# A change to a kernel

A Trainium2 kernel in raw Bass. Each change is traced through the code before it is run; then its result is given, and at the end why.

## The inputs

From the reference program:

~~~python
D_MODEL = 1024
BATCH = 1
SEQ = 256
DEPTH = 2
D_FF = 2816
D_MIX = D_MODEL
POOL_CH = D_MIX // 2
POOL_WINDOWS = (2, 4, 8, 16)
POOL_GROUPS = len(POOL_WINDOWS)
POOL_GC = POOL_CH // POOL_GROUPS
CONV_CH = D_MIX - POOL_CH
CONV_WIDTH = 31
AB_IN = POOL_CH + 2 * CONV_CH
SGU_CH = D_MIX
SGU_HEADS = 8
SGU_HC = SGU_CH // SGU_HEADS
CHUNK = 128
N_EVEN = (DEPTH + 1) // 2
N_ODD = DEPTH // 2
EPS = 1e-6
kernel_name = "hybrid_pool_conv_sgu_macaron"
_drawn_inputs = setup_inputs
def setup_inputs(seed: int = 0) -> dict:
    key = jax.random.key(seed)
    ks = iter(jax.random.split(key, 32))
    def nrm(shape, scale):
        return jax.random.normal(next(ks), shape, jnp.float32) * scale
    def gain(shape):
        return 1.0 + nrm(shape, 0.05)
    return {
        "x": nrm((BATCH, SEQ, D_MODEL), 1.0),
        "ffn1_norm": gain((DEPTH, D_MODEL)),
        "ffn1_w_in": nrm((DEPTH, D_MODEL, 2 * D_FF), D_MODEL ** -0.5),
        "ffn1_w_out": nrm((DEPTH, D_FF, D_MODEL), D_FF ** -0.5),
        "mix_norm": gain((DEPTH, D_MODEL)),
        "ffn2_norm": gain((DEPTH, D_MODEL)),
        "ffn2_w_in": nrm((DEPTH, D_MODEL, 2 * D_FF), D_MODEL ** -0.5),
        "ffn2_w_out": nrm((DEPTH, D_FF, D_MODEL), D_FF ** -0.5),
        "ab_w_in": nrm((N_EVEN, D_MODEL, AB_IN), D_MODEL ** -0.5),
        "pool_w": nrm((N_EVEN, POOL_GROUPS, POOL_GC, POOL_GC), POOL_GC ** -0.5),
        "pool_b": nrm((N_EVEN, POOL_GROUPS, POOL_GC), 0.02),
        "pool_scale": 0.5 + nrm((N_EVEN, POOL_CH), 0.05),
        "conv_w": nrm((N_EVEN, CONV_WIDTH, CONV_CH), CONV_WIDTH ** -0.5),
        "conv_b": nrm((N_EVEN, CONV_CH), 0.02),
        "conv_ln_g": gain((N_EVEN, CONV_CH)),
        "conv_ln_b": nrm((N_EVEN, CONV_CH), 0.02),
        "ab_w_out": nrm((N_EVEN, D_MIX, D_MODEL), D_MIX ** -0.5),
        "sgu_w_in": nrm((N_ODD, D_MODEL, 2 * SGU_CH), D_MODEL ** -0.5),
        "sgu_ln_g": gain((N_ODD, SGU_CH)),
        "sgu_ln_b": nrm((N_ODD, SGU_CH), 0.02),
        "sgu_w": nrm((N_ODD, SGU_HEADS, CHUNK, CHUNK), CHUNK ** -0.5),
        "sgu_b": 1.0 + nrm((N_ODD, SGU_HEADS, CHUNK), 0.05),
        "sgu_w_out": nrm((N_ODD, SGU_CH, D_MODEL), SGU_CH ** -0.5),
        "final_norm": gain((D_MODEL,)),
    }
def setup_inputs(seed=0):
    import zlib
    import numpy as np
    out = dict(_drawn_inputs(seed))
    spreads = {}
    factors = {'pool_b': 7.805,
     'conv_b': 3.172,
     'conv_ln_b': 6.462,
     'sgu_ln_g': 3.727,
     'sgu_ln_b': 8.0,
     'sgu_b': 3.485}
    for name, (base, spread) in spreads.items():
        noise = np.random.default_rng([zlib.crc32(name.encode()), seed]).standard_normal(out[name].shape)
        drawn = base * np.exp(spread * noise) if base else spread * noise
        out[name] = __import__('jax').numpy.asarray(drawn.astype(out[name].dtype))
    for name, factor in factors.items():
        out[name] = (out[name] * factor).astype(out[name].dtype)
    return out
~~~

## The kernel

This version passes the check below. Parts that the changes do not touch are left out, as marked.

~~~python
from contextlib import ExitStack
import concourse.bass as bass
from concourse import mybir
ALU = mybir.AluOpType
ACT = mybir.ActivationFunctionType
F32 = mybir.dt.float32
F32R = mybir.dt.float32r
I32 = mybir.dt.int32
P = 128
EPS = 1e-6
POOL_WINDOWS = (2, 4, 8, 16)
WARM_UP = 4
SLAB = 2048
WIDTH = 256
WIDE = 512
RAW = 3
RING = 6
def at(count, per, i):
    return count if i is None else i * per + count
def hybrid_trunk(nc, x, ffn1_norm, ffn1_w_in, ffn1_w_out, mix_norm, ffn2_norm, ffn2_w_in, ffn2_w_out,
                 ab_w_in, pool_w, pool_b, pool_scale, conv_w, conv_b, conv_ln_g, conv_ln_b, ab_w_out,
                 sgu_w_in, sgu_ln_g, sgu_ln_b, sgu_w, sgu_b, sgu_w_out, final_norm, out):
    _, T, D = x.shape
    TT = T // P
    KD = D // P
    FF = ffn1_w_out.shape[1]
    STEPS = FF // WIDTH
    POOL_CH = pool_scale.shape[1]
    CONV_CH = conv_b.shape[1]
    TAPS = conv_w.shape[1]
    CT = CONV_CH // P
    G = len(POOL_WINDOWS)
    HEADS = sgu_w.shape[1]
    HALF = D // 2
    assert TT == 2 and KD * WIDTH == SLAB and 2 * D == SLAB and STEPS == 11
    assert ffn1_norm.shape[0] == 2 and POOL_CH == G * P and CT == 4 and HEADS == 8 and G == 4
    FFN_SLABS, MIX0_SLABS, MIX1_SLABS = 3 * STEPS, 10, 12
    stages = [("ffn", ffn1_w_in[0], ffn1_w_out[0], ffn1_norm[0]), ("mix0", None, None, mix_norm[0]),
              ("ffn", ffn2_w_in[0], ffn2_w_out[0], ffn2_norm[0]),
              ("ffn", ffn1_w_in[1], ffn1_w_out[1], ffn1_norm[1]), ("mix1", None, None, mix_norm[1]),
              ("ffn", ffn2_w_in[1], ffn2_w_out[1], ffn2_norm[1])]
    gains = [s[3] for s in stages] + [final_norm]
    slabs_of = {"ffn": FFN_SLABS, "mix0": MIX0_SLABS, "mix1": MIX1_SLABS}
    banks_of = {"ffn": STEPS, "mix0": 4, "mix1": 4}
    units_of = {"ffn": STEPS, "mix0": 2, "mix1": 2}
    gated_of = {"ffn": 2 * STEPS, "mix0": 2, "mix1": 0}
    base, fill0, ffn0, unit0, gated0 = [0], [0], [0], [0], [0]
    for kind, *_ in stages:
        base.append(base[-1] + slabs_of[kind])
        fill0.append(fill0[-1] + banks_of[kind])
        ffn0.append(ffn0[-1] + (STEPS if kind == "ffn" else 0))
        unit0.append(unit0[-1] + units_of[kind])
        gated0.append(gated0[-1] + gated_of[kind])
    TOTAL = base[-1]
    order = []
    for k, (kind, *_) in enumerate(stages):
        order += [("norm", k, t, h) for t in range(TT) for h in ((0, 1) if k else (1,))]
        if kind == "mix0":
# ... lines 59 to 66 left out
    with ExitStack() as ctx:
        def sb(name, shape, dt=F32):
            return ctx.enter_context(nc.sbuf_tensor(name, shape, dt))
        def sem(name):
            return ctx.enter_context(nc.semaphore(name))
# ... lines 72 to 75 left out
        xs = sb("xs", [P, TT, D])
# ... lines 77 to 99 left out
        ROOTS = 2 * (len(stages) + 1) + 2
        CONSTS = 11
        ga = ctx.enter_context(nc.psum_tensor("ga", [P, 2, T], F32))
        ub = ctx.enter_context(nc.psum_tensor("ub", [P, 2, T], F32))
        row = [b[:, :, :].rearrange("p a b -> p (a b)") for b in (ga, ub)]
        acc = [[ctx.enter_context(nc.psum_tensor(f"acc{t}{h}", [P, HALF], F32)) for h in range(2)]
               for t in range(TT)]
        tp = [ctx.enter_context(nc.psum_tensor(f"tp{b}", [P, 512], F32)) for b in range(2)]
        LEAD = TAPS - 1
        o = 0
        def space(n, rows=P):
            nonlocal o
            o += n
            assert o <= scratch.shape[1]
            return scratch[0:rows, o - n:o]
# ... lines 115 to 127 left out
        EARLY, PE_TAPS, SEEDS = 10, 21, 8
        PAIRS = (TAPS - SEEDS - 1) // 2
# ... lines 130 to 142 left out
        DIAGS = 2 * KD
        gain_rows = xs[0:KD, 1, HALF:HALF + P]
        def gain_count(k):
            return 16 * (k // 2 + k % 2)
        TURNS = STEPS - 1
        Q = 32
        blocks = xs[:, 0, 0:WIDE].rearrange("p (b c t j) -> p b c t j", b=4, c=2, t=TT)
        block_rows = xs[:, 0, 0:WIDE].rearrange("p (b f) -> p b f", b=4)
        turn_rows = xs[:, 1, 0:WIDE].rearrange("p (a f) -> p a f", a=4)
        turn = xs[:, 1, 0:WIDE].rearrange("p (a m j) -> p m a j", a=4, m=2 * TT)
        def by_quarters(tile, slot):
            return tile[:, 2 * slot:2 * slot + 2, :].rearrange("p c (t a j) -> p (c t) a j", t=TT, a=4)
        def tap_diag(m):
            m %= DIAGS
            if m < 2:
                return spare[:, m * P:(m + 1) * P]
            return (xs if m < KD else gain)[:, 1, m % KD * P:(m % KD + 1) * P]
# ... lines 160 to 185 left out
        gated = sem("gated")
        blocks_ready = sem("blocks_ready")
        turn_landed = sem("turn_landed")
        hidden_full = sem("hidden_full")
        ga_free = sem("ga_free")
# ... lines 191 to 198 left out
        ms_ready = sem("ms_ready")
# ... lines 200 to 231 left out
        def _(sp):
            def load(n, dst, src, i=None):
                if n >= RAW or i is not None:
                    sp.wait_ge(lo_split, at(n - RAW + 1, RING, i))
                for a in range(2):
                    sp.dma_start(dst(raw[:, n % RAW, :])[a], src[a]).then_inc(raw_landed[n % RAW], 16)
            def whole(slab, width):
                both = slab.rearrange("p (c n) -> p c n", n=width)
                k = SLAB // width // 2
                return both[:, 0:k], both[:, k:2 * k]
            def load_in(n, w, o, i=None):
                src = in_view(w)[:, :, o:o + WIDTH]
                load(n, lambda slab: whole(slab, WIDTH), (src[:, 0:KD // 2], src[:, KD // 2:]), i)
            def load_out(n, w, c, i=None):
                src = out_view(w)[:, c, :]
                load(n, lambda slab: whole(slab, D), (src[:, 0:1], src[:, 1:2]), i)
            def load_rows(n, w, half, o, i=None):
                src = in_view(w)[:, 4 * half:4 * half + 4]
                def columns(slab):
                    both = slab.rearrange("p (c n) -> p c n", n=WIDE)
                    return both[:, :, 0:WIDTH], both[:, :, WIDTH:]
                load(n, columns, [src[:, :, c] for c in o], i)
            def gain_load(k):
                if k >= 3:
                    sp.wait_ge(xs_ready, 4 * (k - 2))
                if k == 3:
                    sp.wait_ge(slab_used, base[2])
                sp.dma_start(gain[:, k % 2, :], gains[k].rearrange("(a d) -> a d", a=1).broadcast_to([P, D]))\
                    .then_inc(gain_landed[k % 2], 16)
            def in_view(w):
                return w.rearrange("(c p) n -> p c n", p=P)
            def out_view(w):
                return w.rearrange("(c p) n -> p c n", p=P)
            def pair(o, other, i=None):
                if i is None:
                    return slice(o, o + WIDTH), slice(o + other, o + other + WIDTH)
                return bass.ds(i * (2 * WIDTH) + o, WIDTH), bass.ds(i * (2 * WIDTH) + (o + other), WIDTH)
            def load_x(t, h):
                c = slice(h * HALF, (h + 1) * HALF)
                sp.dma_start(xres[:, t, c], x[0, t * P:(t + 1) * P, c]).then_inc(x_landed[t][h], 16)
            def load_quarters(n, w, half, o):
                src = in_view(w)[:, 4 * half:4 * half + 4]
                slab = raw[:, n, :].rearrange("p (c n) -> p c n", n=WIDE)
                for a, landed in ((0, early_landed[n]), (2, raw_landed[n])):
                    for j, c in enumerate(o):
                        sp.dma_start(slab[:, a:a + 2, j * WIDTH:(j + 1) * WIDTH], src[:, a:a + 2, c])\
                            .then_inc(landed, 16)
            for k, (kind, w_in, w_out, _) in enumerate(stages):
                b = base[k]
                if kind == "ffn":
                    if k == 0:
                        load_x(0, 0)
                        load_quarters(0, w_in, 0, pair(0, FF))
                        load_x(1, 0)
                        load_x(0, 1)
                        load_x(1, 1)
                        load_quarters(1, w_in, 1, pair(0, FF))
                    else:
                        load_rows(b, w_in, 0, pair(0, FF))
                        load_rows(b + 1, w_in, 1, pair(0, FF))
                    def turn(i, run):
                        for j in range(2):
                            n, s = b + 2 + 3 * j, 1 + j
                            for a in range(2):
                                load_rows(n + a, w_in, a, pair(s * WIDTH, FF, i), run)
                            load_out(n + 2, w_out, bass.ds(i * 4 + 2 * (s - 1), 2), run)
                    turn(0, None)
                    if k == 0:
                        sp.dma_start(pw, pool_w[0].rearrange("g c d -> c g d")).then_inc(mix0_landed, 16)
                        sp.dma_start(tap_rows, conv_w[0]).then_inc(mix0_landed, 16)
                        rows = [pool_b[0], pool_scale[0].rearrange("(c p) -> c p", p=P),
                                conv_b[0].rearrange("(c p) -> c p", p=P),
                                conv_ln_g[0].rearrange("(c p) -> c p", p=P),
                                conv_ln_b[0].rearrange("(c p) -> c p", p=P)]
                        for r, src in enumerate(rows):
                            sp.dma_start(col_rows[r * CT:(r + 1) * CT, :], src).then_inc(mix0_landed, 16)
                    with sp.Fori(1, (STEPS - 3) // 2) as i:
                        turn(i, i)
                    if k == 2:
                        sp.wait_ge(slab_used, base[2])
                        sp.dma_start(ln_g, sgu_ln_g[0].rearrange("(a d) -> a d", a=1).broadcast_to([P, D]))\
                            .then_inc(mix1_landed, 16)
                        sp.dma_start(ln_b, sgu_ln_b[0].rearrange("(a d) -> a d", a=1).broadcast_to([P, D]))\
                            .then_inc(mix1_landed, 16)
                        sp.dma_start(scratch[:, 4096:4096 + HEADS * P],
                                     sgu_b[0].rearrange("(a h) s -> a (h s)", a=1).broadcast_to([P, HEADS * P]))\
                            .then_inc(mix1_landed, 16)
                    n = b + 2 + 3 * (STEPS - 3)
                    for s in (STEPS - 2, STEPS - 1):
                        for a in range(2):
                            load_rows(n + a, w_in, a, pair(s * WIDTH, FF))
                        n += 2
                    for s in range(STEPS - 3, STEPS):
                        load_out(n, w_out, slice(2 * s, 2 * s + 2))
                        n += 1
                elif kind == "mix0":
                    gate, a = POOL_CH + CONV_CH, POOL_CH
                    for j in range(2):
                        load_rows(b + j, ab_w_in[0], j, pair(gate, a - gate))
                    for j, c in enumerate((gate + WIDTH, a + WIDTH)):
                        load_in(b + 2 + j, ab_w_in[0], c)
                    for j in range(2):
                        load_rows(b + 4 + j, ab_w_in[0], j, pair(0, WIDTH))
                    for j in range(4):
                        load_out(b + 6 + j, ab_w_out[0], slice(2 * j, 2 * j + 2))
                else:
                    for j in range(2):
                        for a in range(2):
                            load_rows(b + 2 * j + a, sgu_w_in[0], a, pair(D + j * WIDE, WIDTH))
                    for j in range(4):
                        load_in(b + 4 + j, sgu_w_in[0], j * WIDTH)
                    sp.wait_ge(slab_used, b)
                    sp.dma_start(spatial_w, sgu_w[0].rearrange("h s t -> s h t"))\
                        .then_inc(spatial_landed, 16)
                    for j in range(4):
                        load_out(b + 8 + j, sgu_w_out[0], slice(2 * j, 2 * j + 2))
                gain_load(k + 1)
            for t in range(TT):
                for h in range(2):
                    sp.wait_ge(scaled[h], t + 1)
                    sp.dma_start(out[0, t * P:(t + 1) * P, h * HALF:(h + 1) * HALF],
                                 xs[:, t, h * HALF:(h + 1) * HALF]).then_inc(out_landed, 16)
            sp.wait_ge(out_landed, 16 * 2 * TT)
        @block.gpsimd
        def _(pool):
# ... lines 357 to 361 left out
            pool.affine_select(out=ident[:, :], in_=ident[:, :], compare_op=ALU.not_equal, fill=1.0,
                               base=0, pattern=[[-1, P]], channel_multiplier=1).then_inc(consts, 1)
            for g, w in enumerate(POOL_WINDOWS):
                pool.memset(window[:, g, :, :], 1.0 / w).then_inc(consts, 1)
            pool.memset(conv_in[:, :, 0:LEAD], 0.0).then_inc(consts, 1)
            pool.iota(cnt_i[:, :], pattern=[[1, 16]], base=1, channel_multiplier=0).then_inc(consts, 1)
            def windows():
                pool.wait_ge(share_done, G + 2)
                n = 0
                for lo, hi in ((0, 2), (2, 3)):
                    part = window[:, :, lo:hi, :].rearrange("p g b t -> p g (b t)")
                    pool.affine_select(out=part, in_=part, compare_op=ALU.is_ge, fill=0.0, base=0,
                                       pattern=[[0, G], [1, (hi - lo) * P]], channel_multiplier=-1)\
                        .then_inc(pool_step, 1)
                    n += 1
                pool.wait_ge(pool_step, n)
                for lo, hi in ((0, 2), (2, 3)):
                    for g, w in enumerate(POOL_WINDOWS):
                        part = window[:, g, lo:hi, :].rearrange("p b t -> p (b t)")
                        pool.affine_select(out=part, in_=part, compare_op=ALU.is_ge, fill=0.0, base=w - 1,
                                           pattern=[[-1, (hi - lo) * P]], channel_multiplier=1)\
                            .then_inc(pool_step, 1)
# ... lines 384 to 391 left out
            def root(lo, hi):
                nonlocal seen
                seen += 1
                pool.wait_ge(eps_ready, seen)
                pool.tensor_tensor(rstd[:, lo:hi], ms_eps[:, lo:hi], minus_half[:, lo:hi], ALU.pow)\
                    .then_inc(rstd_ready, 1)
            for k in range(len(stages) + 1):
                for t in range(TT):
                    root(t, t + 1)
                if k == 0:
                    windows()
                kind = stages[k][0] if k < len(stages) else None
                if kind == "mix0":
                    def low_part(n):
                        pool.wait_ge(lo_split, n)
                        pool.wait_ge(hi_split, n + 1)
                        pool.tensor_tensor(w_lo[:, n % RING, :], raw[:, n % RAW, :],
                                           w_hi[:, n % RING, :].bitcast(F32), ALU.subtract).then_inc(lo_split, 1)
                    for n in (5, 6, 7):
                        low_part(base[k] + n)
                    pool.wait_ge(conv_step, tap_done[CT - 1])
                    for n in range(PAIRS):
                        pool.wait_ge(product_ready, 2 * n + 3)
                        if n:
                            pool.wait_ge(added, n)
                        pool.tensor_tensor(pair_sums, pair_sums, products[n % len(products)], ALU.add)\
                            .then_inc(added, 1)
                    pool.wait_ge(added, PAIRS)
                    pool.tensor_tensor(y[:, CT - 1, :], pair_sums[:, 0, :], pair_sums[:, 1, :], ALU.add)\
                        .then_inc(added, 1)
                    low_part(base[k] + 8)
                    root(0, TT)
                if kind == "mix1":
                    pool.wait_ge(spatial_landed, 16)
                    pool.affine_select(out=spatial_w, in_=spatial_w, compare_op=ALU.is_ge, fill=0.0, base=0,
                                       pattern=[[0, HEADS], [-1, P]], channel_multiplier=1)\
                        .then_inc(mask_ready, 1)
                    root(0, TT)
        @block.scalar
        def _(act):
# ... lines 432 to 435 left out
            def split(n, i=None):
                act.wait_ge(raw_landed[n % RAW], at(32 * (n // RAW + 1), 32 * RING // RAW, i))
                if n >= RING:
                    act.wait_ge(slab_used, at(n - RING + 1, RING, i))
                act.activation(w_hi[:, n % RING, :], raw[:, n % RAW, :], ACT.Copy).then_inc(hi_split, 1)
            def split_to(n):
                nonlocal nxt
                while nxt <= min(n, TOTAL - 1):
                    split(nxt)
                    nxt += 1
            def norm(k, t):
                for h in range(2):
                    act.wait_ge(x_ready, 4 * (k - 1) + 2 * t + h + 1)
                    act.activation(xs[:, t, h * HALF:(h + 1) * HALF], xres[:, t, h * HALF:(h + 1) * HALF],
                                   ACT.Square, scale=float(D) ** -0.5,
                                   accum_out=ms[:, t, h:h + 1]).then_inc(ms_ready, 1)
                for h in range(2):
                    n = small[("norm", k, t, h)]
                    act.wait_ge(small_full, n + 1)
                    act.activation(xn_hi[:, 4 * h:4 * h + 4, t * P:(t + 1) * P],
                                   tp[n % 2][:, :].rearrange("p (c t) -> p c t", c=4), ACT.Copy)\
                        .then_inc(xn_hi_ready, 1)
            def piece(n, lo, hi, landed):
                act.wait_ge(landed, 32)
                act.activation(w_hi[:, n, lo:hi], raw[:, n, lo:hi], ACT.Copy)\
                    .then_inc(hi_split if hi == SLAB else hi_piece, 1)
            def square(t, h):
                act.wait_ge(x_landed[t][h], 16)
                c = slice(h * HALF, (h + 1) * HALF)
                act.activation(xs[:, t, c], xres[:, t, c], ACT.Square, scale=float(D) ** -0.5,
                               accum_out=ms[:, t, h:h + 1]).then_inc(ms_ready, 1)
            def chunk_hi(c, t, bank, a):
                return act.activation(xn_hi[:, c, t * P:(t + 1) * P], bank[:, a * P:(a + 1) * P], ACT.Copy,
                                      scale=gain_cols[:, c:c + 1])
            def pair_hi(t, p):
                act.wait_ge(pair_full, 2 * t + p + 1)
                chunk_hi(2 * p, t, acc[t][p], 0)
                chunk_hi(2 * p + 1, t, acc[t][p], 1).then_inc(first_hi, 1)
            def second_hi(t):
                n = small[("norm", 0, t, 1)]
                act.wait_ge(small_full, n + 1)
                for a in range(3):
                    chunk_hi(4 + a, t, tp[n % 2], a)
                chunk_hi(7, t, tp[n % 2], 3).then_inc(first_hi, 1)
# ... lines 480 to 504 left out
            def final(t):
                last = len(stages)
                for h in range(2):
                    act.wait_ge(x_ready, 4 * (last - 1) + 2 * t + h + 1)
                    c, o = slice(h * HALF, (h + 1) * HALF), (2 * t + h) * HALF
                    act.activation(scratch[:, o:o + HALF], xres[:, t, c], ACT.Square, scale=float(D) ** -0.5,
                                   accum_out=ms[:, t, h:h + 1]).then_inc(ms_ready, 1)
                act.wait_ge(gained, 2 * t + 2)
                act.wait_ge(rstd_ready, ROOTS - 1 + t)
                act.activation(xs[:, t, HALF:], xs[:, t, HALF:], ACT.Copy, scale=rstd[:, t:t + 1])\
                    .then_inc(scaled[1], 1)
            def gate(n, f, func, i=None, per=2):
                act.wait_ge(slab_used, at(n + 1, RING, i))
                if f:
                    act.wait_ge(ub_free, at(f, per, i))
                act.activation(sgh[:, 0, :, :], ga[:, :, :], func).then_inc(ga_free, 1)
            def gate_rows(t, n, r, f, func, i=None, per=2, scaled=False):
                if t == 0:
                    act.wait_ge(first_rows, at(r + 1, per, i))
                else:
                    act.wait_ge(slab_used, at(n + 2, RING, i))
                if f:
                    act.wait_ge((ga_free, ub_free)[t], at(f, per, i))
                if scaled:
                    if n == 0:
                        act.wait_ge(rstd_ready, t + 1)
                    act.activation(sgh[:, 0, t, :], row[t][:, 0:WIDTH], func, scale=rstd[:, t:t + 1])\
                        .then_inc(gated, 1)
                else:
                    act.activation(sgh[:, 0, t, :], row[t][:, 0:WIDTH], func).then_inc(gated, 1)
            def to_turn(d, i=None):
                act.wait_ge(blocks_ready, at(2 * d, 2 * TT, i))
                for a in range(4):
                    act.dma_start(turn_rows[:, a, :], block_rows[Q * a:Q * (a + 1)]).then_inc(turn_landed, 16)
            def hidden_hi(slot, d, i=None):
                act.wait_ge(turn_landed, at(64 * d, 128, i))
                act.activation(by_quarters(act_hi, slot), turn, ACT.Copy).then_inc(h_hi_done, 1)
            def last_hi(count):
                act.wait_ge(hidden_full, count)
                act.activation(act_hi[:, 4:6, :], tp[0][:, :].rearrange("p (j t) -> p j t", j=2),
                               ACT.Copy).then_inc(h_hi_done, 1)
            for k, (kind, *_) in enumerate(stages):
                b, f = base[k], fill0[k]
                if k == 0:
                    opening()
                else:
                    norm(k, 0)
                    split_to(b)
                    norm(k, 1)
                    split_to(b + (1 if kind == "ffn" else 3))
                r, e = unit0[k], ffn0[k]
                if kind == "ffn":
                    late = k == 0
                    if k:
                        gate_rows(0, b, r, f, ACT.Silu)
                        split_to(b + 3)
                        gate_rows(1, b, r, f, ACT.Silu)
                    split_to(b + 4)
                    d = e // STEPS * TURNS
                    to_turn(d + 1)
                    split_to(b + 5)
                    with act.Fori(0, (STEPS - 3) // 2) as i:
                        for j in range(2):
                            n, s = b + 2 + 3 * j, 1 + j
                            hidden_hi(j, d + s, i)
                            split(n + 4, i)
                            gate_rows(0, n, r + s, f + s, ACT.Silu, i, scaled=late)
                            gate_rows(1, n, r + s, f + s, ACT.Silu, i, scaled=late)
                            split(n + 5, i)
                            to_turn(d + s + 1, i)
                            split(n + 6, i)
                    nxt += 3 * (STEPS - 3)
                    n = b + 2 + 3 * (STEPS - 3)
                    for s in (STEPS - 2, STEPS - 1):
                        hidden_hi((s - 1) % 2, d + s)
                        split_to(n + 5)
                        gate_rows(0, n, r + s, f + s, ACT.Silu, scaled=late)
                        gate_rows(1, n, r + s, f + s, ACT.Silu, scaled=late)
                        if s == STEPS - 1:
                            last_hi(e // STEPS + 1)
                        else:
                            split_to(n + 6)
                            to_turn(d + TURNS)
                        split_to(n + 7)
                        n += 2
                elif kind == "mix0":
                    gate_rows(0, b, r, f, ACT.Sigmoid)
                    gate_rows(1, b, r, f, ACT.Sigmoid)
                    split_to(b + 4)
                    n = small[("hidden", k)]
                    act.wait_ge(small_full, n + 1)
                    act.wait_ge(consts, CONSTS)
                    act.activation(conv_in[:, 0:2, LEAD:], tp[n % 2][:, :].rearrange("p (j t) -> p j t", j=2),
                                   ACT.Copy).then_inc(small_free, 1)
                    split_to(b + 5)
                    def build_taps(lo, hi):
                        for m in range(lo, hi):
                            if m >= DIAGS:
                                act.wait_ge(tap_used, m - DIAGS + 1)
                            c, q = pe_taps[m]
                            act.activation(tap_diag(m), ident[:, :], ACT.Copy, scale=taps[:, c, q:q + 1])\
                                .then_inc(tap_built, 1)
                    def multiply(lo, hi):
                        for m in range(lo, hi):
                            n, a = (m - 1) // 2, (m - 1) % 2
                            if n >= len(products) and a == 0:
                                act.wait_ge(added, n - len(products) + 1)
                            to = products[n % len(products)][:, a, :] if m else pair_sums[:, 1, :]
                            q = SEEDS + m
                            act.activation(to, conv_in[:, CT - 1, q:q + T], ACT.Copy,
                                           scale=taps[:, CT - 1, q:q + 1]).then_inc(product_ready, 1)
                    def rows_out(t):
                        if t == 0:
                            act.wait_ge(first_rows, r + 2)
                        else:
                            act.wait_ge(slab_used, b + 6)
                        act.activation(u[:, t, :], row[t], ACT.Copy).then_inc((ga_free, ub_free)[t], 1)
                    def pooled_out(j):
                        n = small[("pooled", j)]
                        act.wait_ge(small_full, n + 1)
                        act.activation(pooled[:, 2 * j:2 * j + 2, :],
                                       tp[n % 2][:, :].rearrange("p (g t) -> p g t", g=2), ACT.Copy)\
                            .then_inc(small_free, 1)
                    def pool_out(j):
                        n = small[("pool", j)]
                        act.wait_ge(small_full, n + 1)
                        for a, done in ((0, mixed_ready), (1, small_free)):
                            g = 2 * j + a
                            act.activation(mixed[:, g, :], tp[n % 2][:, a * T:(a + 1) * T], ACT.Identity,
                                           bias=pool_bias[:, g:g + 1], scale=cols[:, 1, g:g + 1]).then_inc(done, 1)
                        act.wait_ge(mixed_ready, j + 1)
                        act.wait_ge(small_free, n + 1)
                        act.activation(act_hi[:, 2 * j:2 * j + 2, :], mixed[:, 2 * j:2 * j + 2, :], ACT.Copy)\
                            .then_inc(mix_hi, 1)
# ... lines 639 to 705 left out
        def _(dve):
# ... lines 707 to 710 left out
            def split(n, i=None):
                dve.wait_ge(hi_split, at(n + 1, RING, i))
                dve.tensor_tensor(w_lo[:, n % RING, :], raw[:, n % RAW, :], w_hi[:, n % RING, :].bitcast(F32),
                                  ALU.subtract).then_inc(lo_split, 1)
            def split_to(n):
                nonlocal nxt
                while nxt <= min(n, TOTAL - 1):
                    split(nxt)
                    nxt += 1
            def own(instruction):
                nonlocal steps
                steps += 1
                instruction.then_inc(dve_step, 1)
                return steps
            def root_wait(value):
                nonlocal roots
                roots += 1
                value.then_inc(eps_ready, 1)
                dve.wait_ge(rstd_ready, roots)
            def norm(k, t):
                scale = 0.5 if stages[k - 1][0] == "ffn" else 1.0
                if t == 0:
                    dve.wait_ge(first_out, k)
                else:
                    dve.wait_ge(slab_used, base[k])
                for h in range(2):
                    xh = xres[:, t, h * HALF:(h + 1) * HALF]
# ... lines 738 to 755 left out
            def final(t):
                last = len(stages)
                if t == 0:
                    dve.wait_ge(first_out, last)
                for h in range(2):
                    if t == 1:
                        if h == 0:
                            dve.wait_ge(half_out, 1)
                        else:
                            dve.wait_ge(slab_used, base[last])
                    xh = xres[:, t, h * HALF:(h + 1) * HALF]
                    dve.scalar_tensor_tensor(out=xh, in0=acc[t][h][:, :], scalar=0.5, in1=xh,
# ... lines 768 to 780 left out
            def piece(n, lo, hi, count):
                if hi == SLAB:
                    dve.wait_ge(hi_split, count)
                else:
                    dve.wait_ge(hi_piece, count)
                dve.tensor_tensor(w_lo[:, n, lo:hi], raw[:, n, lo:hi], w_hi[:, n, lo:hi].bitcast(F32),
                                  ALU.subtract).then_inc(lo_split if hi == SLAB else lo_piece, 1)
            def chunk_lo(c, t, bank, a):
                tok = slice(t * P, (t + 1) * P)
                return dve.scalar_tensor_tensor(out=xn_lo[:, c, tok], in0=bank[:, a * P:(a + 1) * P],
                                                scalar=gain_cols[:, c:c + 1], in1=xn_hi[:, c, tok].bitcast(F32),
                                                op0=ALU.mult, op1=ALU.subtract)
            def pair_lo(t, p):
                dve.wait_ge(first_hi, 2 * t + p + 1)
                chunk_lo(2 * p, t, acc[t][p], 0)
                chunk_lo(2 * p + 1, t, acc[t][p], 1).then_inc(first_lo, 1)
            def second_lo(t):
                n = small[("norm", 0, t, 1)]
                dve.wait_ge(first_hi, 5 + t)
                for a in range(3):
                    chunk_lo(4 + a, t, tp[n % 2], a)
                chunk_lo(7, t, tp[n % 2], 3).then_inc(small_free, 1)
            def mean_eps(t, squares):
                nonlocal roots
                roots += 1
                dve.wait_ge(ms_ready, squares)
                dve.tensor_scalar(ms_eps[:, t:t + 1], ms[:, t, 0:1], ms[:, t, 1:2], EPS, ALU.add, ALU.add)\
                    .then_inc(eps_ready, 1)
# ... lines 809 to 834 left out
            def product(n, f, out):
                dve.wait_ge(slab_used, n + 1)
                dve.wait_ge(ga_free, f + 1)
                dve.tensor_tensor(out, ub[:, :, :], sgh[:, 0, :, :], ALU.mult).then_inc(ub_free, 1)
            def product_rows(t, g, turned=0, i=None, scaled=False):
                if turned and t == 0:
                    dve.wait_ge(hidden_full, turned)
                dve.wait_ge(gated, at(g + t + 1, 4, i))
                if scaled:
                    if g == 0:
                        dve.wait_ge(rstd_ready, t + 1)
                    dve.scalar_tensor_tensor(out=sgh[:, 1, t, :], in0=row[t][:, WIDTH:WIDE],
                                             scalar=rstd[:, t:t + 1], in1=sgh[:, 0, t, :], op0=ALU.mult,
                                             op1=ALU.mult).then_inc((ga_free, ub_free)[t], 1)
                else:
                    dve.tensor_tensor(sgh[:, 1, t, :], row[t][:, WIDTH:WIDE], sgh[:, 0, t, :], ALU.mult)\
                        .then_inc((ga_free, ub_free)[t], 1)
            def to_blocks(t, f, i=None):
                dve.wait_ge((ga_free, ub_free)[t], at(f + 1, 2, i))
                dve.transpose(blocks[:, :, :, t, :].rearrange("p b c j -> p c b j"),
                              sgh[:, 1, t, :].rearrange("p (c i b) -> p c b i", c=2, b=4))\
                    .then_inc(blocks_ready, 1)
            def hidden_lo(slot, e, i=None):
                dve.wait_ge(h_hi_done, at(e + 1, 2, i))
                dve.tensor_tensor(by_quarters(act_lo, slot), turn, by_quarters(act_hi, slot).bitcast(F32),
                                  ALU.subtract).then_inc(h_done, 1)
            def last_lo(e):
                dve.wait_ge(h_hi_done, e + 1)
                dve.tensor_tensor(act_lo[:, 4:6, :], tp[0][:, :].rearrange("p (j t) -> p j t", j=2),
                                  act_hi[:, 4:6, :].bitcast(F32), ALU.subtract).then_inc(h_done, 1)
            def shares():
                dve.wait_ge(consts, CONSTS)
                for g, w in enumerate(POOL_WINDOWS):
                    dve.tensor_scalar(share[:, g, :], cnt_i[:, :], float(w), None, ALU.min)\
                        .then_inc(share_done, 1)
                dve.wait_ge(share_done, G)
                dve.reciprocal(share[:, :, :], share[:, :, :]).then_inc(share_done, 1)
                dve.wait_ge(share_done, G + 1)
                dve.tensor_copy(window[:, :, 0, 0:16], share[:, :, :]).then_inc(share_done, 1)
            for k, (kind, *_) in enumerate(stages):
                b, f, e = base[k], fill0[k], ffn0[k]
                if k == 0:
                    opening()
                else:
                    norm(k, 0)
                    split_to(b)
                    norm(k, 1)
                    split_to(b + (1 if kind == "ffn" else 3))
                g = gated0[k]
                if kind == "ffn":
# ... lines 885 to 1041 left out
        def _(pe):
            def three(dst, s_hi, s_lo, m_hi, m_lo, start, stop):
                pe.matmul(dst, s_hi, m_hi, start=start, stop=False)
                pe.matmul(dst, s_hi, m_lo, start=False, stop=False)
                return pe.matmul(dst, s_lo, m_hi, start=False, stop=stop)
            def slab_ready(n, i=None):
                pe.wait_ge(lo_split, at(n + 1, RING, i))
            def slab_in(n, bank, between=None):
                for j in range(2):
                    if between is not None and j == 1:
                        between()
                    for c in range(KD):
                        o = c * WIDTH + j * P
                        mm = three(bank[:, j, :], w_hi[:, n % RING, o:o + P], w_lo[:, n % RING, o:o + P],
                                   xn_hi[:, c, :], xn_lo[:, c, :], c == 0, c == KD - 1)
                return mm
            def rows_in(n, t, half, fresh=None, between=None):
                tok = slice(t * P, (t + 1) * P)
                if fresh is not None:
                    pe.wait_ge(small_free, fresh + half + 1)
                for a in range(4):
                    if between is not None and a in between:
                        between[a]()
                    c, o = 4 * half + a, slice(a * WIDE, (a + 1) * WIDE)
                    mm = three(row[t], xn_hi[:, c, tok], xn_lo[:, c, tok], w_hi[:, n % RING, o],
                               w_lo[:, n % RING, o], c == 0, c == KD - 1)
                return mm
            def slab_out(n, t, tile, start, stop, between=None, half=None, parts=(0, 1)):
                tok = slice(t * P, (t + 1) * P)
                for c in parts:
                    if between is not None and c == 1:
                        between()
                    for h in range(2):
                        o = slice(c * D + h * HALF, c * D + (h + 1) * HALF)
                        mm = three(acc[t][h][:, :], act_hi[:, tile + c, tok], act_lo[:, tile + c, tok],
                                   w_hi[:, n % RING, o], w_lo[:, n % RING, o], start and c == 0, stop and c == 1)
                        if half is not None and (c, h) == (1, 0):
                            mm.then_inc(half, 1)
                return mm
            def small_bank(name):
                n = small[name]
                if n >= 2:
                    pe.wait_ge(small_free, n - 1)
                return tp[n % 2]
            def transposes(k, t, halves=(0, 1)):
                for h in halves:
                    bank = small_bank(("norm", k, t, h))
                    if k:
                        pe.wait_ge(xs_ready, 4 * (k - 1) + 2 * t + h + 1)
                    else:
                        pe.wait_ge(x_landed[t][h], 16)
                    for c in range(4):
                        o = h * HALF + c * P
                        mm = pe.transpose(bank[:, c * P:(c + 1) * P], (xs if k else xres)[:, t, o:o + P],
                                          ident[:, :])
                    mm.then_inc(small_full, 1)
            def first_unit(k, f):
                b = base[k]
                fresh = [small[("norm", k, t, 0)] for t in range(TT)]
                late = {2: lambda: transposes(k, 1, (0,)), 3: lambda: transposes(k, 1, (1,))}
                pe.wait_ge(ga_free, f)
                slab_ready(b)
                rows_in(b, 0, 0, fresh[0])
                slab_ready(b + 1)
                rows_in(b + 1, 0, 1, fresh[0], late).then_inc(first_rows, 1)
                pe.wait_ge(ub_free, f)
                rows_in(b, 1, 0, fresh[1]).then_inc(slab_used, 1)
                rows_in(b + 1, 1, 1, fresh[1]).then_inc(slab_used, 1)
# ... lines 1110 to 1128 left out
            def first_pairs(t):
                pe.wait_ge(x_landed[t][0], 16)
                for p in range(2):
                    for a in range(2):
                        o = (2 * p + a) * P
                        mm = pe.transpose(acc[t][p][:, a * P:(a + 1) * P], xres[:, t, o:o + P], ident[:, :])
                    mm.then_inc(pair_full, 1)
            def opening_unit():
                chunk_rows(0, 0, 0, {2: lambda: first_pairs(1), 3: lambda: transposes(0, 0, (1,))})
                chunk_rows(0, 1, 0, {3: lambda: transposes(0, 1, (1,))})\
                    .then_inc(slab_used, 1)
                chunk_rows(1, 0, 1, {}).then_inc(first_rows, 1)
                chunk_rows(1, 1, 1, {}).then_inc(slab_used, 1)
            def unit(n, f, i=None):
                if n == 2 and i is None:
                    pe.wait_ge(lo_piece, 5)
                else:
                    slab_ready(n, i)
                pe.wait_ge(ga_free, at(f, 2, i))
                rows_in(n, 0, 0, between={2: lambda: slab_ready(2)} if n == 2 and i is None else None)
                pe.wait_ge(ub_free, at(f, 2, i))
                rows_in(n, 1, 0).then_inc(slab_used, 1)
                slab_ready(n + 1, i)
                rows_in(n + 1, 0, 1).then_inc(first_rows, 1)
                rows_in(n + 1, 1, 1).then_inc(slab_used, 1)
            def turned():
                for j in range(2):
                    for t in range(TT):
                        o = j * T + t * P
                        mm = pe.transpose(tp[0][:, o:o + P], sgh[:, 1, t, j * P:(j + 1) * P], ident[:, :])
                mm.then_inc(hidden_full, 1)
            def hidden(k, f):
                bank = small_bank(("hidden", k))
                pe.wait_ge(ub_free, f + 1)
                for j in range(2):
                    for t in range(TT):
                        o = j * T + t * P
                        mm = pe.transpose(bank[:, o:o + P], sgh[:, 1, t, j * P:(j + 1) * P], ident[:, :])
                mm.then_inc(small_full, 1)
            def open_bank(n, which, f, i=None, per=2):
                bank, free = ((ga, ga_free), (ub, ub_free))[which]
                slab_ready(n, i)
                pe.wait_ge(free, at(f, per, i))
                return bank
            def full_in(n, which, f, i=None, per=2):
                slab_in(n, open_bank(n, which, f, i, per)).then_inc(slab_used, 1)
# ... lines 1175 to 1192 left out
            def warm_up(count):
                for _ in range(count):
                    pe.matmul(ga[:, 0, 0:P], ones[:, :], avg[:, :], start=True, stop=True)
# ... lines 1196 to 1203 left out
            for k, (kind, *_) in enumerate(stages):
                b, f, e = base[k], fill0[k], ffn0[k]
                if kind == "ffn":
# ... lines 1207 to 1210 left out
                    def step_out(n, slot, done, start, i=None):
                        slab_ready(n, i)
                        pe.wait_ge(h_done, at(done, 2, i))
                        for t in range(TT):
                            mm = slab_out(n, t, 2 * slot, start, False)
                        mm.then_inc(slab_used, 1)
                    def step(j, start, i=None):
                        n = b + 2 + 3 * j
                        unit(n, f + 1 + j, i)
                        step_out(n + 2, j, e + 1 + j, start, i)
# ... lines 1221 to 1265 left out
                    def convolve(lo, hi):
                        for m in range(lo, hi):
                            c, q = pe_taps[m]
                            pe.wait_ge(tap_built, m + 1)
                            pe.matmul(ga[:, 0, :], tap_diag(m), conv_in[:, c, q:q + T], start=m == 0,
                                      stop=m == PE_TAPS - 1).then_inc(tap_used, 1)
# ... lines 1272 to 1298 left out
                    def mean(c):
                        return pe.matmul(ub[:, 0, :], avg[:, :], y[:, c, :], start=c == 0, stop=c == 2)
# ... lines 1301 to 1319 left out
                    def spread():
                        bank = small_bank("spread")
                        pe.wait_ge(rstd_ready, 2 * (k + 1) + 1)
                        for t in range(TT):
                            mm = pe.matmul(bank[:, t * P:(t + 1) * P], rstd[:, t:t + 1].broadcast_to([P, P]),
                                           ident[:, :], start=True, stop=True)
                        mm.then_inc(small_full, 1)
# ... lines 1327 to 1341 left out
                    def spatial(j):
                        bank = small_bank(("spatial", j))
                        pe.wait_ge(small_free, small[("spatial_w", 1)] + 1)
                        for a in range(2):
                            for t in range(TT):
                                h = 2 * j + a
                                pe.wait_ge(v_ready, t + 1)
                                o = (a * TT + t) * P
                                mm = pe.matmul(bank[:, o:o + P], xs[:, t, h * P:(h + 1) * P], spatial_wT[:, h, :],
                                               start=True, stop=True)
                        mm.then_inc(small_full, 1)
# ... lines 1353 to 1358 left out
_INS = ['x', 'ffn1_norm', 'ffn1_w_in', 'ffn1_w_out', 'mix_norm', 'ffn2_norm', 'ffn2_w_in', 'ffn2_w_out',
        'ab_w_in', 'pool_w', 'pool_b', 'pool_scale', 'conv_w', 'conv_b', 'conv_ln_g', 'conv_ln_b', 'ab_w_out',
        'sgu_w_in', 'sgu_ln_g', 'sgu_ln_b', 'sgu_w', 'sgu_b', 'sgu_w_out', 'final_norm']
_OUTS = [((1, 256, 1024), 'float32')]
def kernel(**inputs):
# ... lines 1364 to 1369 left out
    for name in _INS:
        a = _np.ascontiguousarray(inputs[name])
        arrays[f"in_{name}_dram"] = a
        args.append(nc.dram_tensor(f"in_{name}_dram", a.shape, _mybir.dt.from_np(a.dtype), kind="ExternalInput").ap())
    for i, (shape, dtype) in enumerate(_OUTS):
        dt = _mybir.dt.from_np(_np.dtype(dtype))
        args.append(nc.dram_tensor(f"out_{i}_dram", shape, dt, kind="ExternalOutput").ap())
# ... lines 1377 to 1381 left out
~~~

## The check

Each version is built for the chip and then run in the instruction-level simulator with its race detector on. The run must end, and the outputs must be finite and agree with the reference within bounds. A version can fail by a data race, a semaphore race, a deadlock, NaN or inf, wrong values, a read of memory that it has not written, or a refusal by the build. The simulator fills memory that was never written with NaN and refuses most reads of bytes that still belong to an earlier tile. The race detector takes semaphore waits and drains, with what follows from them, as order. Queue order serves between TensorE's matmuls and transposes, except in the row-tile case below; on another engine it does not order a compute instruction's write after an earlier compute instruction's read, whatever the distance. It also counts as data races, when nothing orders them, two engines on one PSUM bank and 32-partition quadrant, reads included; two matmuls from different row tiles of one tiling mode into one bank and quadrant; and two Pool instructions in which different Q7 cores both read or both write the same 16 partitions, the cores being counted from each operand's start partition. A wait on an engine's compute instruction covers its earlier compute instructions. Most reads of SBUF or PSUM bytes last written under another tensor's name are refused, padding included.

## Change 1, to the kernel above

~~~diff
--- before.py
+++ after.py
@@ -251,6 +251,10 @@
                     both = slab.rearrange("p (c n) -> p c n", n=WIDE)
                     return both[:, :, 0:WIDTH], both[:, :, WIDTH:]
                 load(n, columns, [src[:, :, c] for c in o], i)
+            def to_turn(d, i=None):
+                sp.wait_ge(blocks_ready, at(2 * d, 2 * TT, i))
+                for a in range(4):
+                    sp.dma_start(turn_rows[:, a, :], block_rows[Q * a:Q * (a + 1)]).then_inc(turn_landed, 16)
             def gain_load(k):
                 if k >= 3:
                     sp.wait_ge(xs_ready, 4 * (k - 2))
@@ -277,7 +281,8 @@
                         sp.dma_start(slab[:, a:a + 2, j * WIDTH:(j + 1) * WIDTH], src[:, a:a + 2, c])\
                             .then_inc(landed, 16)
             for k, (kind, w_in, w_out, _) in enumerate(stages):
-                b = base[k]
+                b, d = base[k], ffn0[k] // STEPS * TURNS
+                after = k > 0 and stages[k - 1][0] == "ffn"
                 if kind == "ffn":
                     if k == 0:
                         load_x(0, 0)
@@ -288,12 +293,16 @@
                         load_quarters(1, w_in, 1, pair(0, FF))
                     else:
                         load_rows(b, w_in, 0, pair(0, FF))
+                        if after:
+                            to_turn(d)
                         load_rows(b + 1, w_in, 1, pair(0, FF))
                     def turn(i, run):
                         for j in range(2):
                             n, s = b + 2 + 3 * j, 1 + j
                             for a in range(2):
                                 load_rows(n + a, w_in, a, pair(s * WIDTH, FF, i), run)
+                            if j or i is not None:
+                                to_turn(d + s - 1, run)
                             load_out(n + 2, w_out, bass.ds(i * 4 + 2 * (s - 1), 2), run)
                     turn(0, None)
                     if k == 0:
@@ -317,16 +326,24 @@
                                      sgu_b[0].rearrange("(a h) s -> a (h s)", a=1).broadcast_to([P, HEADS * P]))\
                             .then_inc(mix1_landed, 16)
                     n = b + 2 + 3 * (STEPS - 3)
-                    for s in (STEPS - 2, STEPS - 1):
-                        for a in range(2):
-                            load_rows(n + a, w_in, a, pair(s * WIDTH, FF))
-                        n += 2
+                    for a in range(2):
+                        load_rows(n + a, w_in, a, pair((STEPS - 2) * WIDTH, FF))
+                    to_turn(d + STEPS - 3)
+                    for a in range(2):
+                        load_rows(n + 2 + a, w_in, a, pair((STEPS - 1) * WIDTH, FF))
+                    n += 4
                     for s in range(STEPS - 3, STEPS):
+                        if s == STEPS - 2:
+                            to_turn(d + STEPS - 2)
                         load_out(n, w_out, slice(2 * s, 2 * s + 2))
                         n += 1
+                    if k + 1 == len(stages):
+                        to_turn(d + TURNS)
                 elif kind == "mix0":
                     gate, a = POOL_CH + CONV_CH, POOL_CH
                     for j in range(2):
+                        if j:
+                            to_turn(d)
                         load_rows(b + j, ab_w_in[0], j, pair(gate, a - gate))
                     for j, c in enumerate((gate + WIDTH, a + WIDTH)):
                         load_in(b + 2 + j, ab_w_in[0], c)
@@ -337,6 +354,8 @@
                 else:
                     for j in range(2):
                         for a in range(2):
+                            if (j, a) == (0, 1):
+                                to_turn(d)
                             load_rows(b + 2 * j + a, sgu_w_in[0], a, pair(D + j * WIDE, WIDTH))
                     for j in range(4):
                         load_in(b + 4 + j, sgu_w_in[0], j * WIDTH)
@@ -532,10 +551,6 @@
                         .then_inc(gated, 1)
                 else:
                     act.activation(sgh[:, 0, t, :], row[t][:, 0:WIDTH], func).then_inc(gated, 1)
-            def to_turn(d, i=None):
-                act.wait_ge(blocks_ready, at(2 * d, 2 * TT, i))
-                for a in range(4):
-                    act.dma_start(turn_rows[:, a, :], block_rows[Q * a:Q * (a + 1)]).then_inc(turn_landed, 16)
             def hidden_hi(slot, d, i=None):
                 act.wait_ge(turn_landed, at(64 * d, 128, i))
                 act.activation(by_quarters(act_hi, slot), turn, ACT.Copy).then_inc(h_hi_done, 1)
@@ -559,9 +574,7 @@
                         gate_rows(0, b, r, f, ACT.Silu)
                         split_to(b + 3)
                         gate_rows(1, b, r, f, ACT.Silu)
-                    split_to(b + 4)
                     d = e // STEPS * TURNS
-                    to_turn(d + 1)
                     split_to(b + 5)
                     with act.Fori(0, (STEPS - 3) // 2) as i:
                         for j in range(2):
@@ -571,7 +584,6 @@
                             gate_rows(0, n, r + s, f + s, ACT.Silu, i, scaled=late)
                             gate_rows(1, n, r + s, f + s, ACT.Silu, i, scaled=late)
                             split(n + 5, i)
-                            to_turn(d + s + 1, i)
                             split(n + 6, i)
                     nxt += 3 * (STEPS - 3)
                     n = b + 2 + 3 * (STEPS - 3)
@@ -582,9 +594,6 @@
                         gate_rows(1, n, r + s, f + s, ACT.Silu, scaled=late)
                         if s == STEPS - 1:
                             last_hi(e // STEPS + 1)
-                        else:
-                            split_to(n + 6)
-                            to_turn(d + TURNS)
                         split_to(n + 7)
                         n += 2
                 elif kind == "mix0":
~~~

### Trace

1. The diff, hunk by hunk.
 - SP gains `to_turn`: wait on `blocks_ready`, then four DMAs from `block_rows` (xs[:,0,0:512]) to `turn_rows` (xs[:,1,0:512]), +64 on `turn_landed`.
 - The SP stage loop adds `d` and `after`.
 - For `after` ffn stages, `to_turn(d)` goes between the loads of slabs b and b+1.
 - In `turn`, `to_turn(d + s - 1, run)` goes between load n+1 and `load_out` n+2, skipped at j=0 with i None.
 - The tail gets `to_turn(d+8)` after slab b+27 and `to_turn(d+9)` after b+30; the last stage also gets `to_turn(d+TURNS)`.
 - mix0 and mix1 get `to_turn(d)` after slab b.
 - ACT loses its `to_turn` and the three call places, plus `split_to(b + 4)` and `split_to(n + 6)`.

2. Is every turn issued once, in order? Stage 0 has d=0. `turn(0, None)` at j=1 (s=2) issues turn 1. In `Fori(1, 4)`, j=0 waits at(2*(d+0), 4, i) = 4i, and j=1 waits 2+4i. Thus i=1 gives 4 and 6 (turns 2, 3), i=2 turns 4 and 5, i=3 turns 6 and 7. The tail gives 8 and 9, and the next stage gives `to_turn(d')`. For mix0, ffn0[1]=11, so d'=10, wait 20. Stage 2 has d=10, and its last turn is issued in stage 3, where d=22//11*10=20 and `after` is true. Stage 3's last is issued in mix1 with d=30. Stages 2 and 5 follow mixers, so `after` is false. Stage 5 has d=30 and issues 40 itself. All 40 are present; hidden_hi's 64*d values match.

3. Python names. SP defines its own `turn(i, run)`, but `to_turn` uses `turn_rows` and `block_rows`, so the shadowing is harmless. `d` is read when `turn` is called, with the current stage's value. mix0 reassigns `a` and `gate`, not `d`. The remaining ACT code keeps `d = e // STEPS * TURNS`. The removed `split_to` calls are each followed by a larger one (b+5, n+7), so `nxt` ends the same.

4. Can SP stall on `blocks_ready` for a slab it has not loaded? Turn m needs unit m-1, whose slabs are b+3m-4 and b+3m-3 (for m=1, b and b+1). At `to_turn(d+m)` SP has issued through b+3m+3: m=1 gives b+6, m=2 gives b+9, m=8 gives b+27. On ACT, unit m-1's iteration has n=b+3m-4: hidden_hi(d+m-1), split(n+4)=b+3m, two gates, split b+3m+1, split b+3m+2, then the next hidden_hi. All those raw slabs are issued before the DMA. PE's previous step_out uses b+3m-5, also issued.

5. Can a load ahead of `to_turn(d+m)` need that turn itself? Load b+3m+3 waits for `lo_split` at b+3m+1, hence slab b+3m. ACT's hi part of b+3m comes before unit m-1's gate, so it does not need turn m. DVE's low part is in a loop whose body is left out; were it placed after hidden_lo(d+m), SP would wait on itself. The old ACT order only shows that `lo_split` b+3m is reachable before hidden_hi(d+m): split b+3m+2 needs that raw slab. PE's `unit` for step m needs slab b+3m before the step_out that needs turn m, so an early low part is the natural place, but this count stays unproved by printed lines.

6. The tail. `to_turn(d+9)` stands after load b+30, which needs `lo_split` b+28, slab b+27. ACT splits b+27 in the last loop trip before unit 8's gates. Then ACT splits b+28 and b+29, both issued, and hidden_hi(d+9) gets its turn. Its next `split_to(n+5)` is b+31, loaded after the DMA. At s=9 the closing `split_to(n + 7)` reaches b+33, which must be loaded before hidden_hi(d+10). In mix0, mix1 and the `after` branch slab b' = b+33 is loaded first and `to_turn` follows. The old ACT also split b+33 before hidden_hi(d+10), so its load cannot depend on that turn.

7. Between b+32 and that load stands `gain_load(k + 1)`. It waits `xs_ready` 4*(k-1), covering norms through stage k-1, already finished before stage k's units; at k+1=3 it waits `slab_used` base[2], the start of the current stage. Neither needs the pending turn. In the last stage `to_turn(40)` follows b+32, and ACT's splits are capped at TOTAL-1=b+32. No cycle there.

8. Does turn m+1's DMA overwrite xs[:,1,0:512] while turn m is read? Formerly the ACT queue did not order this either, since a DMA write after an engine's read needs a wait. `blocks_ready` covers DVE's earlier work, hidden_lo waits `h_hi_done`, and the same wait is kept. SP's extra order through `lo_split` b+3m+1 is later than the b+3m-1 that ACT got from raw slab b+3m+1. Whatever order the DVE body gave is therefore kept or strengthened.

9. First turn of a stage against PE transposes reading xs. to_blocks follows product_rows, which waits `gated`; ACT's t=1 gate waited `slab_used` b+2, after the transposes. SP gets this through `blocks_ready`. At stage 0, ACT's squares into columns 0 to 511 of xs precede the gates; gain_rows lies at columns from HALF=512, outside the turn area. opening is left out.

10. Did ACT use the lost `blocks_ready` wait for anything else? Its sgh rewrite waits `ga_free`/`ub_free`. hidden_hi waits `turn_landed`, whose DMAs follow SP's `blocks_ready`. act_hi slot reuse for turn s is covered by split b+3s+2, waiting `slab_used` b+3s-3, past step_out slab b+3s-5. In the last stage split b+32 gives b+27 against b+25.

11. DMA legality: the Trainium skill's DMA page says SP and ACT both issue HWDGE and share the 16 engines. The four transfers are the same shapes, and a full 64 is awaited before reading, as that page demands. Stage 0's pool_w loads now queue behind turn 1; their consumers belong to mix0 preparation, in part left out.

12. Weighing: no printed line shows a missed order or a cycle. The riskiest new access is SP's write of `turn_rows`, closed by `sp.wait_ge(blocks_ready, at(2 * d, 2 * TT, i))`. The residual risk is a deadlock through the unseen DVE split order of step 5. The forecast is a pass.

Verdict before the run: it passes the check (chance of passing: 77 in 100).

### Result

The version failed with a data race.

~~~text
RaceCondition: Single-core race (core 0)
WRITE(xs) without proper synchronization with prior op WRITE(xs) which is Activation instruction #12, but this WRITE is only synchronized with Activation instructions through #11. The current op is SDMA packets on HWDGE queue of SP (qSPDynamicHW) engines 0,1,2,3,4,5,6,7,8,9,10,11,12,13,14,15 (#16 on engine 0).
Prior Instruction I-1002 : ACT Activation wait:S[x_landed10]>=16 out=[dt.float32@xs_set+1024:[[2048, 128], [1, 512]], dt.float32@ms_set+2:[[4, 128], [1, 1]]] in=[dt.float32@xres_set+1024:[[2048, 128], [1, 512]], 0, 0.03125, 0] func=ActivationFunctionType.Square  update:S[ms_ready]++1
Current Instruction I-70 :  SP DMACopy wait:S[blocks_ready]>=0 out=[dt.float32@xs_set+1024:[[2048, 128], [1, 1], [1, 128]]] in=[dt.float32@xs_set:[[2048, 32], [128, 4], [1, 128]]] queue=qSPDynamicHW mode=Copy oob_is_err=True cce_op=AluOpType.bypass single_packet=False ant_dge_precooked=False  update:S[turn_landed]+=16
~~~

## Trying a fix

The current instruction is SP's first `turn_rows` DMA (`xs` offset 1024) behind `blocks_ready>=0`; the prior one is ACT #12, the Square into the same half row, and the DMA is ordered only through #11. A zero wait means `to_turn(0)`. `turn(0, None)` passes 0 as `i` and None as `run`, so the added `if j or i is not None:` is true at j=0, s=1, contrary to steps 1 and 2. The position fits: 12 opening DMAs and four for slabs 2 and 3 precede it, numbered from zero #16. The repair must skip that call, since turn 0 does not exist in stage 0, and later ffn stages would repeat `to_turn(d)`. Testing `run` cures every such stage and keeps the j=0 turns inside the Fori loop.

~~~diff
--- before.py
+++ after.py
@@ -302,5 +302,5 @@
                             for a in range(2):
                                 load_rows(n + a, w_in, a, pair(s * WIDTH, FF, i), run)
-                            if j or i is not None:
+                            if j or run is not None:
                                 to_turn(d + s - 1, run)
                             load_out(n + 2, w_out, bass.ds(i * 4 + 2 * (s - 1), 2), run)
~~~

Stage 0 now starts with `to_turn(1)`, whose wait for 2 follows the gates and so the Squares. The loop gives 4 through 14, the tail 16 and 18, and the next stage 20; each turn adds 64 to `turn_landed` once. The extra DMAs of stages 2, 3 and 5 vanish as well. What remains is step 5: a left-out DVE split order could still stall SP before a turn. The mirrored ACT order makes that unlikely. Chance of passing: 80 in 100.

The patched version passed the check.

The patch cures the fault: the run ends without the race, and `to_turn` stays on SP, so no part of the change is given up. It also confirms that the DVE split order doubted in the forecast does not stall SP; calling that unlikely was a guess at left-out lines. That the gates of stage 0 follow its Squares into the turn area also rests on `opening`, which is left out; the passing run agrees with it. The patched version was not run on a chip. The one guard serves all four ffn stages, so no other place needs mending.

## Why change 1 failed

The deciding rule comes from the message: an engine's write and a DMA's write of the same bytes need a synchronised order, and a wait for a count of 0 supplies none. Before the change the first turn was `to_turn(d + 1)` on ACT, behind a wait for 2, and no call for turn 0 existed in stage 0.

A chip would be harmed too, by the code's count (not run). The extra four DMAs add 64 to `turn_landed`, so `hidden_hi` for turn 1, waiting for 64*1, can pass before the real turn 1 lands. The two Square/DMA writes alone may matter less, since the square's sum goes to `ms`.

The trace in hindsight. Step 1 recorded the guard as it is written, "skipped at j=0 with i None", so "contrary to steps 1 and 2" in the try holds for step 2 alone. Step 2 misapplied it: "`turn(0, None)` at j=1 (s=2) issues turn 1" and "All 40 are present". Both leave out the call at j=0, because the None of the call was taken for `i`; with that call in all four ffn stages, 44 turns are issued where 40 are meant. Step 2's "hidden_hi's 64*d values match" is wrong too.

Step 9 is false for the extra call in stage 0: it said SP gets the order "through `blocks_ready`". It is false for the extra calls of stages 2, 3 and 5 too, since their wait for 2*d is met by an earlier stage and does not follow this stage's transposes. Step 8's "kept or strengthened" and step 10's reliance on `turn_landed` fail for the same reason: the count runs 64 ahead from the first turn, and 64 further with each later ffn stage. Step 11's "a full 64 is awaited before reading" falls with it, because the 64 can come from the extra DMAs. Step 12's "no printed line shows a missed order" is false as well, since the printed guard and call show it.

To carry over. When a moved call is guarded by an `is not None` test inside a helper used for both prologue and loop, substitute the prologue's actual arguments by position, and count the calls and their first wait values; a `wait_ge` for 0 orders nothing.
